# A change to a kernel

A Trainium2 kernel in Tile for eight cores. Each change is traced through the code before it is run; then its result is given, and at the end why.

## The inputs

From the reference program:

~~~python
D_MODEL = 1024
BATCH = 1
SEQ = 512
DEPTH = 2
CHUNK = 64
Q_BLOCK = 128
N_BUCKETS = 32
MAX_DISTANCE = 128
EPS = 1e-6
A_HEADS = D_MODEL // 256
A_QK_DIM = 64
A_V_DIM = 2 * A_QK_DIM
A_WIDTH = A_HEADS * A_V_DIM
CONV_CH = D_MODEL // 2
CONV_WIDTH = 31
EVEN_IN = 3 * A_WIDTH + 2 * CONV_CH
GLA_HEADS = 4
GLA_KEY = D_MODEL // 2
GLA_VAL = D_MODEL
GLA_DK = GLA_KEY // GLA_HEADS
GLA_DV = GLA_VAL // GLA_HEADS
GATE_RANK = 16
GATE_TAU = 16.0
ODD_IN = 2 * GLA_KEY + 2 * GLA_VAL + GATE_RANK
PEER_HEADS = 8
N_KEYS = 128
N_EXPERTS = N_KEYS * N_KEYS
PEER_TOPK = 16
PEER_KEY_DIM = 256
PEER_HALF = PEER_KEY_DIM // 2
TOKEN_BLOCK = 128
kernel_name = "hybrid_diffattn_conformer_gla_peer"
_drawn_inputs = setup_float32
def setup_float32(seed: int = 0) -> dict:
    key = jax.random.key(0)
    ks = iter(jax.random.split(key, 32))
    f32 = jnp.float32
    n_even = (DEPTH + 1) // 2
    n_odd = DEPTH // 2
    def nrm(shape, scale):
        return jax.random.normal(next(ks), shape, f32) * scale
    def gain(shape):
        return 1.0 + nrm(shape, 0.02)
    return {
        "x": nrm((BATCH, SEQ, D_MODEL), 1.0),
        "rel_bias": nrm((N_BUCKETS, A_HEADS), 0.1),
        "ln_mix": gain((DEPTH, D_MODEL)),
        "ln_ffn": gain((DEPTH, D_MODEL)),
        "even_w_in": nrm((n_even, D_MODEL, EVEN_IN), D_MODEL ** -0.5),
        "lam_q1": nrm((n_even, A_QK_DIM), 0.1),
        "lam_k1": nrm((n_even, A_QK_DIM), 0.1),
        "lam_q2": nrm((n_even, A_QK_DIM), 0.1),
        "lam_k2": nrm((n_even, A_QK_DIM), 0.1),
        "subln_g": gain((n_even, A_V_DIM)),
        "conv_w": nrm((n_even, CONV_WIDTH, CONV_CH), CONV_WIDTH ** -0.5),
        "conv_b": nrm((n_even, CONV_CH), 0.02),
        "conv_ln_g": gain((n_even, CONV_CH)),
        "conv_ln_b": nrm((n_even, CONV_CH), 0.02),
        "even_w_out": nrm((n_even, A_WIDTH + CONV_CH, D_MODEL), (A_WIDTH + CONV_CH) ** -0.5),
        "odd_w_in": nrm((n_odd, D_MODEL, ODD_IN), D_MODEL ** -0.5),
        "w_gate2": nrm((n_odd, GATE_RANK, GLA_KEY), GATE_RANK ** -0.5),
        "b_gate2": nrm((n_odd, GLA_KEY), 0.1),
        "gla_norm_g": gain((n_odd, GLA_DV)),
        "odd_w_out": nrm((n_odd, GLA_VAL, D_MODEL), GLA_VAL ** -0.5),
        "peer_w_query": nrm((DEPTH, D_MODEL, PEER_HEADS * PEER_KEY_DIM), D_MODEL ** -0.5),
        "peer_sub_keys": nrm((DEPTH, PEER_HEADS, 2, N_KEYS, PEER_HALF), PEER_HALF ** -0.5),
        "peer_u": nrm((DEPTH, N_EXPERTS, D_MODEL), D_MODEL ** -0.5),
        "peer_v": nrm((DEPTH, N_EXPERTS, D_MODEL), 0.25),
        "ln_final": gain((D_MODEL,)),
    }
def setup_float32(seed=0):
    import zlib
    import numpy as np
    out = dict(_drawn_inputs(seed))
    spreads = {}
    factors = {'lam_q1': 63.302,
     'conv_ln_g': 2.825,
     'conv_ln_b': 3.035,
     'gla_norm_g': 14.551,
     'ln_final': 8.117,
     'ln_ffn': 3.034,
     'subln_g': 2.951}
    for name, (base, spread) in spreads.items():
        noise = np.random.default_rng([zlib.crc32(name.encode()), seed]).standard_normal(out[name].shape)
        drawn = base * np.exp(spread * noise) if base else spread * noise
        out[name] = __import__('jax').numpy.asarray(drawn.astype(out[name].dtype))
    for name, factor in factors.items():
        out[name] = (out[name] * factor).astype(out[name].dtype)
    return out
def setup_inputs():
    return {k: jnp.asarray(v).astype(jnp.bfloat16) for k, v in setup_float32(0).items()}
~~~

## The kernel

This version passes the check below. Parts that the changes do not touch are left out, as marked.

~~~python
import math
import numpy as np
from concourse import bass, mybir
F32 = mybir.dt.float32
F16 = mybir.dt.float16
BF16 = mybir.dt.bfloat16
I32 = mybir.dt.int32
ACT = mybir.ActivationFunctionType
OP = mybir.AluOpType
AX = mybir.AxisListType
RG = [list(range(8))]
C8 = ("core_a", "core_b", "hbm")
C4 = ("core_a", "core_b")
NG = 2
T = 512
GT = T // NG
D = 1024
EPS = 1e-6
def input_shard_spec():
    return {
        "rel_bias": (None, C4),
        "conv_w": (None, None, C8),
# ... lines 23 to 28 stand in the diff
def _bucket(rel):
    nb, me = 16, 8
    ret = np.where(rel > 0, nb, 0)
    n = np.abs(rel)
    nf = np.maximum(n, 1).astype(np.float32)
    large = me + (np.log(nf / np.float32(me)) / np.float32(math.log(16.0)) * np.float32(nb - me)).astype(np.int32)
    large = np.minimum(large, nb - 1)
    return ret + np.where(n < me, n, large)
class _Step:
    __slots__ = ("pe", "dve", "act", "lat", "at", "acq", "rel")
    def __init__(self, pe=0.0, dve=0.0, act=0.0, lat=0.0, at=0.0, acq=(), rel=()):
        self.pe, self.dve, self.act, self.lat, self.at = pe, dve, act, lat, at
        self.acq, self.rel = acq, rel
class _Stream:
    def __init__(self, gen, after=(), t0=0.0, prio=0.0):
        self.gen, self.t0, self.prio = gen, t0, prio
        self.after = [a if isinstance(a, tuple) else (a, 0.0) for a in after]
# ... lines 46 to 48 left out
class _Clock(dict):
    def dma(self, nbytes):
        self["dma"] = max(self["dma"], self["now"] + 1.0) + max(nbytes / 345e3, 0.36)
        return self["dma"] + 1.0
def _weave(streams, clk):
    streams = sorted(streams, key=lambda s: s.prio)
    banks = {t: [0.0, 0.0] for t in ("mm", "tp", "c0", "c1")}
    while True:
# ... lines 57 to 78 left out
        lo = min(b[0] for b in best)
# ... lines 80 to 99 left out
C = _Step
def kernel(tc, ins, outs):
    nc = tc.nc
    V, S, P, G, SY = nc.vector, nc.scalar, nc.tensor, nc.gpsimd, nc.sync
    ET = mybir.EngineType
    clk = _Clock(pe=0.0, dve=0.0, act=0.0, dma=0.0, now=0.0)
    AT = {}
    pid = SY.partition_id()
    p64 = SY.snap(pid * 64)
    p128 = SY.snap(pid * 128)
    hd = SY.snap((pid // 2) * 128)
    from contextlib import ExitStack
    with ExitStack() as es:
        cst = es.enter_context(tc.tile_pool(name="cst", bufs=1))
        one = es.enter_context(tc.tile_pool(name="one", bufs=1))
        two = es.enter_context(tc.tile_pool(name="two", bufs=2))
        pmm = es.enter_context(tc.tile_pool(name="pmm", bufs=2, space=bass.MemoryType.PSUM))
        ptp = es.enter_context(tc.tile_pool(name="ptp", bufs=2, space=bass.MemoryType.PSUM))
        psm = es.enter_context(tc.tile_pool(name="psm", bufs=2, space=bass.MemoryType.PSUM))
        es.enter_context(tc.manual_schedule(engines={ET.PE, ET.Activation, ET.DVE, ET.SP}))
        def coll(out_ap, in_ap, stream, us, **kw):
            with tc.collective(replica_groups=RG, shared_outs=[out_ap], sems=1, stream=stream) as cc:
                (recv,) = cc.sems
                n = cc.remote_dma_broadcast_einops(out_ap, in_ap, remote_sem=recv, **kw)
                cc.wait_inc(recv, n, acquire=[out_ap])
            clk["dma"] = max(clk["dma"], clk["now"] + 0.6) + us
            return clk["dma"] + 0.6
        def bmm(ps):
            return pmm.tile([128, 512], F32, name="mm" + ps, tag="mm")
        def bsm(g, n):
            return psm.tile([128, 512], F32, name=f"c{n}{g}", tag=f"c{g}")
        def const(arr, dt, name, pool=cst, tag=None):
            t = pool.tile(list(arr.shape), dt, name=name, **({"tag": tag} if tag else {}))
            d = nc.inline_tensor(np.ascontiguousarray(arr), name=name + "_c")
            SY.dma_start(t[:], d[:])
            return t
        eye = np.eye(128, dtype=np.float32)
# ... lines 137 to 142 stand in the diff
        SY.dma_start(x_nat[:, 1, :], xv[:, 1, :])
        w_in = ins["even_w_in"][0].rearrange("(k p) c -> p k c", p=128)
        wa = one.tile([128, 8, 384], BF16, name="wa", tag="wab")
        id16 = const(eye.astype(np.float16), F16, "id16")
        grow = one.tile([128, D], BF16, name="grow", tag="utq")
        SY.dma_start(grow[:], ins["ln_mix"][0:1, :].broadcast_to([128, D]))
        oh = np.zeros((32, 640), np.float32)
        oh[_bucket(np.arange(640) - 511), np.arange(640)] = 1.0
        rb = cst.tile([32, 1], BF16, name="rb")
        SY.dma_start(wa[:, :, 0:64], w_in[:, :, bass.ds(p64, 64)])
        SY.dma_start(wa[:, :, 64:128], w_in[:, :, bass.ds(512 + p64, 64)])
        SY.dma_start(rb[:], ins["rel_bias"][:, :])
        oh_t = const(oh.astype(np.float16), F16, "oh", two, "ohB2")
        SY.dma_start(wa[:, :, 128:192], w_in[:, :, bass.ds(1536 + p64, 64)])
        SY.dma_start(wa[:, :, 192:256], w_in[:, :, bass.ds(2048 + p64, 64)])
# ... lines 158 to 187 stand in the diff
        gcw, cbf = gn[:, 16:32], gn[:, 32:33]
        g_ffn = [gn[:, 33:41], gn[:, 41:49]]
        g_fin = gn[:, 49:57]
        g_sub = gn[:, 57:58]
        g_gla = gn[:, 58:60]
        lngh = gn[:, 60:68]
        lnbh = gn[:, 68:76]
        idb = cst.tile([128, 128], BF16, name="idb")
        epst = cst.tile([128, 1], F32, name="epst")
        V.memset(epst[:], EPS)
        ones16 = cst.tile([128, 128], BF16, name="ones16")
        V.memset(ones16[:], 1.0)
        onesc = cst.tile([128, 128], F16, name="onesc")
        V.memset(onesc[:], 1.0 / 1024.0)
        onescb = cst.tile([128, 128], BF16, name="onescb")
        V.memset(onescb[:], 1.0 / 1024.0)
        qT = one.tile([128, T], F16, name="qT", tag="qT")
        kT = one.tile([128, T], F16, name="kT", tag="kT")
# ... lines 206 to 212 stand in the diff
        za = one.tile([32, GT], F16, name="za")
# ... lines 214 to 220 stand in the diff
        ST0 = one.tile([128, 128], F32, name="state0")
        STATE = [None]
        iota4 = cst.tile([128, 128, 4], F16, name="iota4")
# ... lines 224 to 232 stand in the diff
            yield st
            V.tensor_scalar(a.bitcast(I32), x.bitcast(I32), 1, None, OP.logical_shift_right)
            yield st
            V.tensor_scalar(y.bitcast(I32), a.bitcast(I32), -1.0, float(0x5F3759DF), OP.mult, OP.add)
            for _ in range(2):
# ... lines 238 to 243 left out
        ss0 = cst.tile([128, 4], F32, name="ss0")
        r0t = [cst.tile([128, 3, 2], F32, name=f"r0t{g}") for g in range(NG)]
# ... lines 246 to 257 left out
        def st_vec():
            yield C(pe=0.1, lat=0.2, at=AT["gp"], acq=("tp",))
            tp = ptp.tile([128, 8, 128], BF16, name="tpg", tag="tp")
            P.transpose(tp[:, 0, 0:33], gpb[0][:, :], idb[0:33, 0:33])
            yield C(dve=0.15, rel=("tp",))
# ... lines 263 to 266 left out
        def st_late():
            yield C(pe=0.1, lat=0.2, at=AT["gp1"], acq=("tp",))
            tp = ptp.tile([128, 8, 128], BF16, name="tpg", tag="tp")
# ... lines 270 to 285 left out
        def st_m(g):
# ... lines 287 to 306 left out
            tps = []
            for j in range(2):
                yield C(pe=0.9, lat=0.2, acq=("tp",))
                tp = ptp.tile([128, 8, 128], F16, name="tpx", tag="tp")
                tps.append(tp)
                for k in range(8):
                    P.transpose(tp[:, k, :], xg[j][:, k * 128:(k + 1) * 128], id16[:])
                yield C(dve=0.0 if j else 0.6, act=0.9 if j else 0.0, lat=0.0 if j else -0.6, rel=("tp",))
                if j:
                    S.copy(hT[g][:, :, j * 128:j * 128 + 128], tp[:])
                else:
                    V.tensor_copy(hT[g][:, :, j * 128:j * 128 + 128], tp[:])
        def st_bias():
            yield C(act=0.2, at=AT["rb"])
            rbb = cst.tile([32, 128], F16, name="rbb")
            S.copy(rbb[:], rb[:].broadcast_to([32, 128]))
            yield C(pe=0.6, lat=0.1, acq=("c0", "c1"))
            frow = one.tile([128, 640], F16, name="frow", tag="gr1")
            for i, (lo, hi) in enumerate(((0, 512), (512, 640))):
                fps = bsm(i, "f")
                P.matmul(fps[:, 0:hi - lo], rbb[:], oh_t[:, lo:hi], start=True, stop=True)
                if i == 0:
                    fp0 = fps
            yield C(act=0.7, rel=("c0", "c1"))
            S.copy(frow[:, 0:512], fp0[:])
            S.copy(frow[:, 512:640], fps[:, 0:128])
# ... lines 333 to 345 stand in the diff
            for g in range(NG):
                yield C(pe=0.4, lat=0.2, at=AT["xo"], acq=("tp",))
                tp = ptp.tile([128, 8, 128], BF16, name="tpo", tag="tp")
                for k in range(8):
                    P.transpose(tp[:, k, 0:32], xo[:, g, k * 128:(k + 1) * 128], idb[0:32, 0:32])
                yield C(act=0.3, rel=("tp",))
                S.copy(XT[g][:], tp[:, :, 0:32])
        def st_ap(g):
            h = hT[g]
            c0 = g * GT
            yield C(pe=1.6, lat=0.2, acq=("mm",))
            ps = bmm("a")
            for k in range(8):
                P.matmul(ps[:, 0:256], wa[:, k, 0:128], h[:, k, :], start=k == 0, stop=k == 7)
            yield C(dve=0.33, act=0.26, rel=("mm",))
            V.tensor_scalar_mul(qT[0:64, c0:c0 + GT], ps[0:64, 0:256], 0.125)
            S.copy(kT[0:64, c0:c0 + GT], ps[64:128, 0:256])
            yield C(pe=1.6, lat=0.2, acq=("mm",))
            ps = bmm("a")
            for k in range(8):
                P.matmul(ps[:, 0:256], wa[:, k, 128:256], h[:, k, :], start=k == 0, stop=k == 7)
            th = one.tile([64, GT], F32, name="th", tag="gt")
            yield from sigm(th[:], ps[64:128, 0:256], 0.26)
            yield C(dve=0.7, rel=("mm",))
            V.tensor_tensor(ub[0:64, 30 + c0:30 + c0 + GT], ps[0:64, 0:256], th[:], OP.mult)
            V.tensor_copy(ub[64:128, 29 + c0:29 + c0 + GT], ub[0:64, 30 + c0:30 + c0 + GT])
            yield C(pe=1.6, lat=0.2, acq=("mm",))
# ... lines 373 to 389 left out
        def st_as(g, jl):
# ... lines 391 to 406 left out
            rz = two.tile([128, 1], F32, name="rz")
# ... lines 408 to 410 left out
            tp = ptp.tile([128, 4, 128], F16, name="tpp", tag="tp")
# ... lines 412 to 422 left out
        def st_ax(g):
            yield C()
            rcv = one.tile([128, 8, 64], F16, name=f"rcvA{g}", tag=f"rcvA{g}")
# ... lines 426 to 430 left out
        def norm(g, gn_, out_dt, act=True):
            x = XT[g]
            yield C(act=0.3)
            sq = one.tile([128, 8, 32], BF16, name=f"nsq{g}", tag=f"sq{g}")
# ... lines 435 to 451 left out
            xn = one.tile([128, 8, 32], out_dt, name=f"xn{g}", tag=f"xn{g}")
            V.tensor_tensor(xn[:], xg[:], y.unsqueeze(1).broadcast_to([128, 8, 32]), OP.mult)
            XN[g] = xn
        def st_ga(g, kmajor=False):
            yield C()
            ag = one.tile([128, 8, 8, 32], F16, name=f"ag{g}", tag=f"ag{g}")
            AG[g] = ag
            xn = XN[g]
# ... lines 460 to 474 left out
        def st_b1(g):
            rcv = RA[g]
# ... lines 477 to 480 left out
            sq = one.tile([128, 128], BF16, name=f"bsq{g}", tag=f"bsq{g}")
# ... lines 482 to 494 left out
        def st_b2(g):
            rcv = RA[g]
# ... lines 497 to 511 left out
            pv = bsm(g, "b")
# ... lines 513 to 536 left out
        SRC, SK, UTN = [None] * 16, [None], [0, 0]
        def paced(items):
            for tile_of, src, nbytes, note, cond in items:
                while cond is not None and not cond():
                    yield C(at=clk["now"] + 0.3)
                yield C(dve=0.07, at=max(clk["dma"] - 1.6, 0.0))
                dst, corner = tile_of()
                V.memset(corner, 0.0)
                SY.dma_start(dst, src)
                a = clk.dma(nbytes)
                if note:
                    note(a)
        def it_u(l, i0, n, tag):
            out, h = [], []
            for i in range(0, n, 2):
                def tile_of(i=i):
                    if i == 0:
                        h.append(one.tile([128, n, D], BF16, name="ust", tag=tag))
                    return h[0][:, i:i + 2, :], h[0][:, i, 0:1]
                def note(a, i=i):
                    for j in range(i, i + 2):
                        SRC[i0 + j] = (h[0][:, j, :], a)
                out.append((tile_of, ins["peer_u"][l, (i0 + i) * 128:(i0 + i + 2) * 128, :].rearrange("(i p) d -> p i d", p=128),
                            2 ** 19, note, None))
            return out
        def it_w(dst, src, n=2):
            out = []
            for k in range(0, 8, n):
                def tile_of(k=k):
                    if dst[0] is None:
                        dst[0] = one.tile([128, 8, D], BF16, name="wo", tag="wo")
# ... lines 568 to 603 stand in the diff
            tp = ptp.tile([128, 8, 128], BF16, name="tpu", tag="tp")
            for k in range(8):
                P.transpose(tp[:, k, :], src[:, k * 128:(k + 1) * 128], idb[:])
            yield C(act=0.0 if dve else 0.9, dve=0.6 if dve else 0.0, lat=-0.9, rel=("tp",))
            if dve:
                V.tensor_copy(dst, tp[:])
            else:
                S.copy(dst, tp[:])
        def st_ut(l, lo=0, hi=16):
            if lo == 0:
                UT[0] = one.tile([128, 8, 2048], BF16, name="ut", tag="utq")
            for i in range(lo, hi):
                while SRC[i] is None:
                    yield C(at=clk["now"] + 0.3)
                yield from transposes(UT[0][:, :, i * 128:(i + 1) * 128], *SRC[i])
# ... lines 619 to 665 stand in the diff
            V.scalar_tensor_tensor(sx.bitcast(I32), sc[:].rearrange("p (s n) -> p s n", n=128).bitcast(I32), -128,
                                   iotn[:].unsqueeze(1).broadcast_to([128, 4, 128]), OP.bitwise_and, OP.bitwise_or)
            v16 = one.tile([128, 2, 2, 16], F32, name="v16")
            sy = sxy[:, 1]
# ... lines 670 to 680 left out
            yield from top16([v16[:, s // 2, s % 2, :] for s in range(4)], [sx[:, s, :] for s in range(4)],
# ... lines 682 to 684 left out
            V.tensor_scalar(ix[:], v16[:].bitcast(I32), 127, None, OP.bitwise_and)
            cand = one.tile([128, 2, NCAND], F32, name="cand")
            code = one.tile([128, 2, NCAND], F32, name="code")
            def grid(src, dst):
                o = 0
                for a, n, b in SEG:
                    V.tensor_tensor(dst[:, :, o:o + n * b].rearrange("p h (a b) -> p h a b", b=b),
                                    src[:, :, 0, a:a + n].unsqueeze(3).broadcast_to([128, 2, n, b]),
                                    src[:, :, 1, 0:b].unsqueeze(2).broadcast_to([128, 2, n, b]), OP.add)
# ... lines 694 to 701 left out
            yield from top16([c16[:, h, :] for h in hs], [cand[:, h, :] for h in hs], [ctmp[:, h, :] for h in hs], 54)
            yield C(dve=0.2, lat=0.1)
            e = one.tile([128, 2, NCAND], F32, name="e")
            V.tensor_tensor(e[:], cand[:], c16[:, :, 0:1].broadcast_to([128, 2, NCAND]), OP.subtract)
# ... lines 706 to 722 left out
            V.tensor_reduce(z[:], ctmp[:], AX.X, OP.add)
            m16 = one.tile([128, 32], F32, name="m16")
            yield from top16([m16[:, h * 16:h * 16 + 16] for h in hs], [code[:, h, :] for h in hs],
                             [ctmp[:, h, :] for h in hs], 54)
# ... lines 727 to 751 stand in the diff
                return jf[:, i, lo * 4:(lo + n) * 4].rearrange("p (b t) -> p b t", t=4).unsqueeze(2).broadcast_to([128, n, 128, 4])
            gs = one.tile([128, 8, 16, 32], F16, name="gs", tag="t8")
            for b0 in range(0, 8, 2):
                yield C(dve=1.8, lat=0.2)
                A = two.tile([128, 2, 128, 4], F16, name="ohA", tag="ohA")
                B = two.tile([128, 2, 128, 4], F16, name="ohB", tag="ohB2")
                io = iota4[:].unsqueeze(1).broadcast_to([128, 2, 128, 4])
                V.tensor_tensor(A[:], io, tb(0, b0, 2), OP.is_equal)
                V.tensor_tensor(B[:], io, tb(1, b0, 2), OP.is_equal)
                V.tensor_tensor(B[:], B[:], tb(2, b0, 2), OP.mult)
                for b in range(2):
                    yield C(pe=0.3, lat=0.2, acq=(f"c{g}",))
                    pg = bsm(g, "g")
                    for t in range(4):
                        P.matmul(pg[:, t * 128:(t + 1) * 128], B[:, b, :, t], A[:, b, :, t], start=True, stop=True)
                    t0 = (b0 + b) * 4
                    yield C(act=0.48, lat=-0.5, rel=(f"c{g}",))
                    S.copy(gs[:, :, :, t0:t0 + 4].rearrange("p s i t -> p t (s i)"), pg[:].rearrange("p (t c) -> p t c", t=4))
            yield C()
            gr = one.tile([128, 8, 16, 32], F16, name=f"gr{g}", tag=f"gr{g}")
            GR[g] = gr
            yield C(at=coll(gr[:].rearrange("p r i t -> p r (i t)"), gs[:].rearrange("p r i t -> p r (i t)"), f"g{g}", 2.95,
# ... lines 774 to 779 stand in the diff
                while UTN[l] < i0 + 2:
                    yield C(at=clk["now"] + 0.3)
                ut = UT[0]
                for i in range(2):
                    yield C(pe=1.05, acq=() if i else ("mm",))
                    if i == 0:
                        ps = bmm("u")
                    for k in range(8):
                        P.matmul(ps[:, i * 256:(i + 1) * 256], ut[:, k, (i0 + i) * 128:(i0 + i + 1) * 128], ag[:, :, k, :],
                                 start=k == 0, stop=k == 7)
                yield C(act=0.48, lat=-0.5, rel=("mm",))
                S.activation(co[:, i0:i0 + 2, :], ps[:].rearrange("p (i t) -> p i t", i=2), ACT.Gelu_apprx_tanh)
        def st_gate(g):
            co, gr = CO[g], GR[g]
            for i in range(0, 16, 2):
# ... lines 795 to 831 stand in the diff
            V.tensor_tensor(XT[g][:], ps[:, 0:256].rearrange("p (k t) -> p k t", t=32), XT[g][:], OP.add)
        def st_lg():
            w2 = ins["odd_w_in"][0].rearrange("(k p) c -> p k c", p=128)
            wb = one.tile([128, 8, 528], BF16, name="wb", tag="wab")
            WB[0] = wb
            out = []
            for o, w, so in ((512, 16, 3072), (128, 128, 512 + hd), (256, 128, 1024 + p128), (384, 128, 2048 + p128), (0, 128, hd)):
                out.append((lambda o=o, w=w: (wb[:, :, o:o + w], wb[:, 0, o:o + 1]),
                            w2[:, :, bass.ds(so, w)], 2 ** 19 if w > 16 else 2 ** 18, None, None))
            tri = np.zeros((128, 128), np.float32)
            cind = np.zeros((128, 2), np.float32)
# ... lines 843 to 846 left out
            yield from paced(out + it_c(tri_t, tri.astype(np.float16), "tri") + it_c(cind_t, cind.astype(np.float16), "cind"))
            SY.dma_start(wg2[0:16, :], ins["w_gate2"][0])
            SY.dma_start(wg2[16:17, :], ins["b_gate2"][:, :])
        def st_lw():
            yield from paced(it_w(WO1, ins["odd_w_out"][0]))
        def st_c1(g):
            if g == 0:
                S.preload_act_table_set(LNEXP)
            yield from reduce(g)
            yield from norm(g, g_mix[1], F16, g == 0)
            yield from st_ga(g, kmajor=True)
        RG_ = [None] * NG
        def st_g(g):
            wb, ag = WB[0], AG[g]
# ... lines 861 to 925 left out
            sh = one.tile([128, 4, 128], F16, name="gsh")
# ... lines 927 to 963 left out
            snd = one.tile([128, 8, 48], F32, name=f"sndG{g}", tag=f"snd{g}")
# ... lines 965 to 971 left out
            rcv = one.tile([128, 8, 48], F32, name=f"rcvG{g}", tag=f"rcvA{g}")
# ... lines 973 to 975 left out
        def st_h(g):
            rcv = RG_[g]
# ... lines 978 to 998 left out
        def st_f(g):
# ... lines 1000 to 1007 left out
            sq = one.tile([128, 8, 32], BF16, name=f"nsq{g}", tag=f"sq{g}")
            S.activation(sq[:], x[:], ACT.Square)
            yield C(pe=0.9, lat=-0.6, acq=("tp", f"c{g}"))
            tp = ptp.tile([128, 8, 128], BF16, name="tpy", tag="tp")
# ... lines 1012 to 1020 left out
            else:
                yield C(dve=0.1, lat=0.1, rel=(f"c{g}",))
                V.tensor_scalar(m, ps[0:32, 0:1], 1.0 / D, EPS, OP.mult, OP.add)
                yield from rsqrt(m, y, a, b)
            yield C(act=0.5, dve=0.5, rel=("tp",))
            yo = [two.tile([32, 512], BF16, name="yo", tag="ohA") for _ in range(2)]
            tv = tp[0:32, :, :].rearrange("p k d -> p (k d)")
            S.activation(yo[0][:], tv[:, 0:512], ACT.Copy, scale=y)
            V.tensor_scalar(yo[1][:], tv[:, 512:1024], y, None, OP.mult)
            for h in range(2):
                ya = one.tile([32, 8, 512], BF16, name=f"ya{g}{h}", tag=("wo", "utq", "co0", "t8")[2 * g + h])
                coll(ya[:], yo[h][:], f"g{g}", 0.75, repeat="R t d -> S t R d")
                SY.dma_start(outs[0][0, g * GT:(g + 1) * GT, h * 512:(h + 1) * 512].rearrange("(r t) d -> t r d", t=32), ya[:])
        def K(gen, *after, t0=0.0, prio=0.0):
            s = _Stream(gen, after, t0, prio)
            streams.append(s)
            return s
# ... lines 1038 to 1044 left out
        ac = [K(st_ac(g), *ap[:g + 1], vec, t0=14, prio=0.6 + g) for g in range(2)]
        own = K(st_own(), bias, prio=1.8)
        late = K(st_late(), bias, prio=1.8)
        ax = [K(st_ax(g), *as_[g], ac[g]) for g in range(2)]
        b1 = [K(st_b1(g), ax[g], late, own, prio=2 + g) for g in range(2)]
# ... lines 1050 to 1088 stand in the diff
                b3 = [K(st_h(g), gg[g], lw, prio=2 + g) for g in range(2)]
            else:
                for g in range(2):
                    K(st_f(g), v[g], prio=2 + g)
        _weave(streams, clk)
~~~

## The check

Each version is built for the chip and then run in the instruction-level simulator with its race detector on. The run must end, and the outputs must be finite and agree with the reference within bounds. A version can fail by a data race, a semaphore race, a deadlock, NaN or inf, wrong values, a read of memory that it has not written, or a refusal by the build. The simulator fills memory that was never written with NaN and refuses most reads of bytes that still belong to an earlier tile. Tile gives a tile its slot at its first write; tiles of one tag take their slots in the order in which the code first writes them, while other ready work may be reordered; a deadlock over slots is found when the kernel is built. The race detector takes semaphore waits and drains, with what follows from them, as order. Queue order serves between TensorE's matmuls and transposes, except in the row-tile case below; on another engine it does not order a compute instruction's write after an earlier compute instruction's read, whatever the distance. It also counts as data races, when nothing orders them, two engines on one PSUM bank and 32-partition quadrant, reads included; two matmuls from different row tiles of one tiling mode into one bank and quadrant; and two Pool instructions in which different Q7 cores both read or both write the same 16 partitions, the cores being counted from each operand's start partition. A wait on an engine's compute instruction covers its earlier compute instructions. Most reads of SBUF or PSUM bytes last written under another tensor's name are refused, padding included.

## Change 1, to the kernel above

~~~diff
--- before.py
+++ after.py
@@ -23,6 +23,8 @@
         "conv_b": (None, C8),
         "w_gate2": (None, None, C4),
         "b_gate2": (None, C4),
+        "peer_w_query": (None, None, C8),
+        "peer_sub_keys": (None, C8, None, None, None),
         "peer_u": (None, C8, None),
         "peer_v": (None, C8, None),
     }
@@ -137,6 +139,14 @@
         GELU = "gelu_apprx_tanh_and_others"
         LNEXP = "natural_log_exp_and_others"
         S.preload_act_table_set(LNEXP)
+        gp = [one.tile([n, 128], F16, name=f"gp{i}", tag=f"sq{i}") for i, n in enumerate((33, 43))]
+        gpb = [t[:].bitcast(BF16) for t in gp]
+        V.memset(gp[0][:], 0.0)
+        cvw = ins["conv_w"][0]
+        G.dma_start(gpb[0][16:31, :], cvw[0:30, :].rearrange("(k o) c -> k (o c)", o=2))
+        G.dma_start(gpb[0][31:32, 0:64], cvw[30:31, :])
+        G.dma_start(gpb[0][32:33, :].rearrange("r (i c) -> r i c", i=2), ins["conv_b"][0:1, :].unsqueeze(1).broadcast_to([1, 2, 64]))
+        G.dma_start(gpb[0][0:16, :], ins["ln_mix"].rearrange("l (k p) -> (l k) p", p=128))
         x_nat = one.tile([128, 4, D], BF16, name="x_nat", tag="t8")
         xv = ins["x"][0].rearrange("(t p) d -> p t d", p=128)
         SY.dma_start(x_nat[:, 0, :], xv[:, 0, :])
@@ -158,30 +168,22 @@
         SY.dma_start(wa[:, :, 256:384], w_in[:, :, bass.ds(1024 + hd, 128)])
         SY.dma_start(x_nat[:, 2, :], xv[:, 2, :])
         SY.dma_start(x_nat[:, 3, :], xv[:, 3, :])
-        gp = [one.tile([n, 128], F16, name=f"gp{i}", tag=f"sq{i}") for i, n in enumerate((33, 43))]
-        gpb = [t[:].bitcast(BF16) for t in gp]
-        V.memset(gp[0][:], 0.0)
-        cvw = ins["conv_w"][0]
-        SY.dma_start(gpb[0][16:31, :], cvw[0:30, :].rearrange("(k o) c -> k (o c)", o=2))
-        SY.dma_start(gpb[0][31:32, 0:64], cvw[30:31, :])
-        SY.dma_start(gpb[0][32:33, :].rearrange("r (i c) -> r i c", i=2), ins["conv_b"][0:1, :].unsqueeze(1).broadcast_to([1, 2, 64]))
-        SY.dma_start(gpb[0][0:16, :], ins["ln_mix"].rearrange("l (k p) -> (l k) p", p=128))
         i2 = const(np.tile(np.concatenate([np.eye(64), np.eye(64)], 0), (1, 2)).astype(np.float16), F16, "i2")
         xo = one.tile([32, 2, D], BF16, name="xo", tag="gr0")
         lamt = cst.tile([128, 4, 64], BF16, name="lamt")
+        G.dma_start(gpb[1][0:16, :], ins["ln_ffn"].rearrange("l (k p) -> (l k) p", p=128))
+        for r0, src, n in ((16, ins["ln_final"][:], 8), (24, ins["subln_g"][0], 1), (25, ins["gla_norm_g"][0], 2)):
+            G.dma_start(gpb[1][r0:r0 + n, :], src.rearrange("(k p) -> k p", p=128))
+        for n in ("conv_ln_g", "conv_ln_b"):
+            r0 = 27 if n == "conv_ln_g" else 35
+            G.dma_start(gpb[1][r0:r0 + 8, :].rearrange("r (i c) -> r i c", i=2),
+                         ins[n][0].rearrange("(r c) -> r c", c=64).unsqueeze(1).broadcast_to([8, 2, 64]))
+        for i, k in enumerate(["lam_q1", "lam_k1", "lam_q2", "lam_k2"]):
+            G.dma_start(lamt[:, i, :], ins[k][0:1, :].broadcast_to([128, 64]))
         def loads_late():
-            SY.dma_start(gpb[1][0:16, :], ins["ln_ffn"].rearrange("l (k p) -> (l k) p", p=128))
-            for r0, src, n in ((16, ins["ln_final"][:], 8), (24, ins["subln_g"][0], 1), (25, ins["gla_norm_g"][0], 2)):
-                SY.dma_start(gpb[1][r0:r0 + n, :], src.rearrange("(k p) -> k p", p=128))
-            for n in ("conv_ln_g", "conv_ln_b"):
-                r0 = 27 if n == "conv_ln_g" else 35
-                SY.dma_start(gpb[1][r0:r0 + 8, :].rearrange("r (i c) -> r i c", i=2),
-                             ins[n][0].rearrange("(r c) -> r c", c=64).unsqueeze(1).broadcast_to([8, 2, 64]))
             for g in range(NG):
                 SY.dma_start(xo[:, g, :], ins["x"][0, bass.ds(SY.snap(pid * 32 + g * GT), 32), :])
-            for i, k in enumerate(["lam_q1", "lam_k1", "lam_q2", "lam_k2"]):
-                SY.dma_start(lamt[:, i, :], ins[k][0:1, :].broadcast_to([128, 64]))
-        AT.update(x0=3.0, x1=3.8, x2=10.6, x3=11.4, rb=7.0, gp=12.5, bt=14.0, gp1=20.0, xo=21.0, lam=22.0)
+        AT.update(x0=3.0, x1=3.8, x2=10.6, x3=11.4, rb=7.0, gp=8.5, bt=13.0, gp1=14.0, xo=19.0, lam=17.0)
         clk["dma"] = 12.0
         gn = cst.tile([128, 76], F32, name="gn")
         g_mix = [gn[:, 0:8], gn[:, 8:16]]
@@ -206,7 +208,7 @@
         V.memset(qT[:], 0.0)
         V.memset(kT[:], 0.0)
         vv = one.tile([128, 4, 128], F16, name="vv", tag="vv")
-        ub = one.tile([128, 544], F16, name="ub")
+        ub = one.tile([128, 544], F16, name="ub", tag="gt2")
         V.memset(ub[:], 0.0)
         wg2 = cst.tile([32, 128], BF16, name="wg2")
         V.memset(wg2[:], 0.0)
@@ -214,7 +216,7 @@
         V.memset(za[:], 1.0)
         V.tensor_copy(idb[:], id16[:])
         nlam = cst.tile([128, 1], F32, name="nlam")
-        bt = cst.tile([128, 512], F16, name="bt")
+        bt = one.tile([128, 512], F16, name="bt", tag="gsh")
         diag = one.tile([128, 16, 128], BF16, name="diag", tag="sxy")
         hT = [one.tile([128, 8, GT], F16, name=f"hT{g}", tag=f"ag{g}") for g in range(NG)]
         XT = [one.tile([128, 8, 32], F32, name=f"XT{g}") for g in range(NG)]
@@ -224,9 +226,10 @@
         iotn = cst.tile([128, 128], I32, name="iotn")
         tri_t = cst.tile([128, 128], F16, name="tri")
         cind_t = cst.tile([128, 2], F16, name="cind")
-        skT = one.tile([128, 16, 128], BF16, name="skT")
-        WQ, VT, UT, WB, WO1 = [None], [None], [None], [None], [None]
-        RA, XN, AG, RQ, JF, GR, CO, RV = ([None] * NG for _ in range(8))
+        spread = cst.tile([16, 240], F16, name="spread")
+        skT = one.tile([128, 2, 128], BF16, name="skT")
+        WQ, VT, UT, WB, WO1 = [None], [None, None], [None], [None], [None]
+        RA, XN, AG, RQ, JF, GR, CO, RV, RR = ([None] * NG for _ in range(9))
         def rsqrt(x, y, a, b):
             w = x.shape[-1] / 960.0
             st = C(dve=0.07 + w, lat=0.1)
@@ -333,13 +336,13 @@
             skew = nc.dram_tensor("skew", [129 * 641], F16)
             SY.dma_start(skew[0:128 * 641].rearrange("(p n) -> p n", n=641)[:, 0:640], frow[:])
             SY.dma_start(bt[:], skew[0:128 * 640].rearrange("(p n) -> p n", n=640)[:, 127:639])
-            clk["dma"] = 12.8
+            clk["dma"] = 12.5
             for k in range(3):
                 for tile_of, src, nbytes, note, _ in it_u(0, 2 * k, 2, f"wv{k}"):
                     SY.dma_start(tile_of()[0], src)
                     note(clk.dma(nbytes))
             loads_late()
-            clk["dma"] += 0.8
+            clk["dma"] += 0.4
             yield C(dve=0.1, at=AT['bt'])
             V.memset(bt[0:64, 448:512], -60000.0)
         def st_own():
@@ -568,36 +571,22 @@
                     return dst[0][:, k:k + n, :], dst[0][:, k, 0:1]
                 out.append((tile_of, src.rearrange("(k p) c -> p k c", p=128)[:, k:k + n, :], n * 2 ** 18, None, None))
             return out
-        def it_wq(l, ks=range(8), cond=None):
-            wv = ins["peer_w_query"][l].rearrange("(k p) c -> p k c", p=128)
-            out = []
-            for k in ks:
-                def tile_of(k=k):
-                    if k == 0:
-                        WQ[0] = []
-                    wq = one.tile([128, 2048], BF16, name="wq", tag=f"wv{k}")
-                    WQ[0].append(wq)
-                    return wq[:], wq[:, 0:1]
-                def note(a):
-                    AT["wq"] = a
-                out.append((tile_of, wv[:, k, :], 2 ** 19, note, cond and (lambda k=k: cond(k))))
-            return out
-        def it_sk(l):
-            out, h = [], []
-            for b in range(2):
-                def tile_of(b=b):
-                    if b == 0:
-                        h.append(one.tile([128, 16, 128], BF16, name="sk"))
-                    return h[0][:, 8 * b:8 * b + 8, :], h[0][:, 8 * b, 0:1]
-                def note(a):
-                    SK[0] = (h[0], a)
-                out.append((tile_of, ins["peer_sub_keys"][l].rearrange("h s n d -> n (h s) d")[:, 8 * b:8 * b + 8, :], 2 ** 19, note, None))
-            return out
+        def it_wq(l):
+            def wq_of():
+                WQ[0] = one.tile([128, 8, 256], BF16, name="wq")
+                return WQ[0][:], WQ[0][:, 0, 0:1]
+            def sk_of():
+                SK[0] = one.tile([128, 2, 128], BF16, name="sk")
+                return SK[0][:], SK[0][:, 0, 0:1]
+            def note(a):
+                AT["sk"] = a
+            return [(wq_of, ins["peer_w_query"][l].rearrange("(k p) c -> p k c", p=128), 2 ** 19, None, None),
+                    (sk_of, ins["peer_sub_keys"][l, 0].rearrange("s n d -> n s d"), 2 ** 17, note, None)]
         def it_c(t, arr, name):
             d = nc.inline_tensor(np.ascontiguousarray(arr), name=name + "_c")
             return [(lambda: (t[:], t[:].rearrange("p a b -> p (a b)")[:, 0:1] if len(t.shape) == 3 else t[:, 0:1]), d[:], 2 ** 17, None, None)]
         def st_load1(part):
-            yield from paced((it_sk(1) if part == 0 else []) + it_u(1, 4 * part, 4, ("t8", "co0", "gr0", "t8")[part]))
+            yield from paced(it_u(1, 4 * part, 4, ("us", "co0", "t8", "us")[part]))
         def transposes(dst, src, at):
             dve = clk["act"] > clk["dve"] - 0.2
             yield C(pe=0.6, lat=0.2, at=at, acq=("tp",))
@@ -619,47 +608,49 @@
                 SRC[i] = None
                 UTN[l] = i + 1
         def st_sk():
-            for b in range(2):
-                sk, at = SK[0]
-                yield from transposes(skT[:, b * 8:b * 8 + 8, :], sk[:, b * 8:b * 8 + 8, :].rearrange("p s d -> p (s d)"), at)
+            yield C(pe=0.2, lat=0.2, at=AT["sk"], acq=("tp",))
+            tp = ptp.tile([128, 8, 128], BF16, name="tps", tag="tp")
+            for p in range(2):
+                P.transpose(tp[:, p, :], SK[0][:, p, :], idb[:])
+            yield C(act=0.26, rel=("tp",))
+            S.copy(skT[:], tp[:, 0:2, :])
+        PEND = []
         def st_lv(l):
             pv = ins["peer_v"][l].rearrange("(i p) c -> p i c", p=128)
-            VT[0] = []
+            VT[l] = []
             out = []
             for k in range(8):
                 def tile_of(k=k):
                     v = one.tile([128, 8, 256], BF16, name="vt", tag=f"wv{k}")
-                    VT[0].append([v, 0.0])
+                    VT[l].append([v, 0.0])
                     return v[:], v[:, 0, 0:1]
                 def note(a, k=k):
-                    VT[0][k][1] = a
+                    VT[l][k][1] = a
+                def cond(k=k):
+                    return k // 2 * 2 in PEND if l else UTN[0] >= 2 * k + 2
                 h = k % 2
-                out.append((tile_of, pv[:, 8 * h:8 * h + 8, (k // 2) * 256:(k // 2) * 256 + 256], 2 ** 19, note, None))
+                out.append((tile_of, pv[:, 8 * h:8 * h + 8, (k // 2) * 256:(k // 2) * 256 + 256], 2 ** 19, note, cond))
             yield from paced(out)
         def st_rq(g):
-            wq = WQ[0]
-            xn = XN[g]
-            q = one.tile([128, 16, 32], F16, name=f"rq{g}", tag="kT" if g else "qT")
+            wq, ag = WQ[0], AG[g]
+            q = one.tile([128, 2, GT], F16, name=f"rq{g}", tag="kT" if g else "qT")
             RQ[g] = q
-            for h in range(2):
-                yield C(pe=1.75, lat=0.2, at=AT["wq"], acq=() if h else (f"c{g}",))
-                if h == 0:
+            for p in range(2):
+                yield C(pe=1.05, lat=0.1, acq=() if p else (f"c{g}",))
+                if p == 0:
                     pq = bsm(g, "q")
-                for c in range(8 * h, 8 * h + 8):
-                    for k in range(8):
-                        P.matmul(pq[:, c * 32:(c + 1) * 32], wq[k][:, c * 128:(c + 1) * 128], xn[:, k, :],
-                                 start=k == 0, stop=k == 7)
-                yield C(act=0.26, lat=-0.2, rel=(f"c{g}",) if h else ())
-                S.copy(q[:, 8 * h:8 * h + 8, :], pq[:, 256 * h:256 * h + 256].rearrange("p (c t) -> p c t", t=32))
+                for k in range(8):
+                    P.matmul(pq[:, p * 256:(p + 1) * 256], wq[:, k, p * 128:(p + 1) * 128], ag[:, :, k, :], start=k == 0, stop=k == 7)
+            yield C(act=0.48, lat=0.1, rel=(f"c{g}",))
+            S.copy(q[:], pq[:].rearrange("p (c t) -> p c t", t=GT))
         def st_rs(g):
             q = RQ[g]
-            yield C(pe=0.45, lat=0.2, acq=(f"c{g}",))
+            yield C(pe=0.3, lat=0.2, acq=(f"c{g}",))
             sc = bsm(g, "sc")
-            for h in range(8):
+            for j in range(2):
                 for p in range(2):
-                    s = (h % 2) * 2 + p
-                    P.matmul(sc[32 * (h // 2):32 * (h // 2) + 32, s * 128:(s + 1) * 128], q[:, 2 * h + p, :],
-                             skT[:, 2 * h + p, :], start=True, stop=True)
+                    s = 2 * j + p
+                    P.matmul(sc[:, s * 128:(s + 1) * 128], q[:, p, j * 128:(j + 1) * 128], skT[:, p, :], start=True, stop=True)
             yield C(dve=0.6, lat=0.1, rel=(f"c{g}",))
             sxy = one.tile([128, 2, 4, 128], F32, name="sxy", tag="sxy")
             sx = sxy[:, 0]
@@ -727,25 +718,41 @@
             yield C(dve=1.2, lat=0.1)
             rz = one.tile([128, 2], F32, name="rzr")
             V.reciprocal(rz[:], z[:])
-            mT = one.tile([128, 32], F32, name="mT")
-            V.transpose(mT[:], m16[:])
-            rzb = one.tile([128, 2, 16], F32, name="rzb")
-            V.tensor_scalar(rzb[:], rz[:].unsqueeze(2).broadcast_to([128, 2, 16]), 1e-6, None, OP.mult)
+            V.tensor_scalar(rz[:], rz[:], 1e-6, None, OP.mult)
             mi = one.tile([128, 32], I32, name="mi")
-            V.tensor_copy(mi[:], mT[:])
-            zT = one.tile([128, 32], F32, name="zT")
-            V.transpose(zT[:], rzb[:].rearrange("p h k -> p (h k)"))
+            V.tensor_copy(mi[:], m16[:])
             dec = one.tile([128, 3, 32], I32, name="dec")
+            V.tensor_scalar(dec[:, 2, :], mi[:], 1023, None, OP.bitwise_and)
             V.tensor_scalar(dec[:, 0, :], mi[:], 17, None, OP.logical_shift_right)
             V.tensor_scalar(dec[:, 1, :], mi[:], 10, 127, OP.logical_shift_right, OP.bitwise_and)
-            V.tensor_scalar(dec[:, 2, :], mi[:], 1023, None, OP.bitwise_and)
+            gu = one.tile([128, 32], F32, name="gu")
+            V.tensor_copy(gu[:], dec[:, 2, :])
+            jd = one.tile([128, 3, 2, 16], F16, name="jd")
+            V.tensor_copy(jd[:, 0:2, :, :], dec[:, 0:2, :].rearrange("p l (j k) -> p l j k", j=2))
+            V.tensor_tensor(gu[:], gu[:], gu[:], OP.mult)
+            V.tensor_tensor(jd[:, 2, :, :], gu[:].rearrange("p (j k) -> p j k", j=2), rz[:].unsqueeze(2).broadcast_to([128, 2, 16]), OP.mult)
+            yield C(pe=0.5, lat=0.2, acq=("tp",))
+            tp = ptp.tile([128, 8, 128], F16, name="tpr", tag="tp")
+            for l in range(3):
+                for j in range(2):
+                    P.transpose(tp[0:16, 2 * l + j, :], jd[:, l, j, :], id16[:])
+            yield C(act=0.75, rel=("tp",))
+            sr = one.tile([16, 8, 3, 32], F16, name="sr", tag=f"snd{g}")
+            S.copy(sr[:].rearrange("p s l t -> p l s t"), tp[0:16, 0:6, :].rearrange("p (l j) (q t) -> p l (j q) t", l=3, t=32))
+            yield C()
+            rr = one.tile([16, 8, 96], F16, name=f"rr{g}", tag=f"rcvA{g}")
+            RR[g] = rr
+            yield C(at=coll(rr[:], sr[:].rearrange("p s l t -> p s (l t)"), f"g{g}", 0.4, rearrange="R p S c -> S p R c"))
+        def st_rj(g):
+            rr = RR[g]
+            yield C(pe=0.3, lat=0.2, acq=(f"c{g}",))
+            pj = bsm(g, "j")
+            for h in range(8):
+                P.matmul(pj[:, 0:96], spread[:, 112 - 16 * h:240 - 16 * h], rr[:, h, :], start=h == 0, stop=h == 7)
+            yield C(act=0.2, rel=(f"c{g}",))
             jf = one.tile([128, 3, 32], F16, name=f"jf{g}")
             JF[g] = jf
-            V.tensor_copy(jf[:, 0:2, :], dec[:, 0:2, :])
-            gu = one.tile([128, 32], F32, name="gu")
-            V.tensor_copy(gu[:], dec[:, 2, :])
-            V.tensor_tensor(gu[:], gu[:], gu[:], OP.mult)
-            V.tensor_tensor(jf[:, 2, :], gu[:], zT[:], OP.mult)
+            S.copy(jf[:], pj[:, 0:96].rearrange("p (l t) -> p l t", t=32))
         def st_rg(g):
             jf = JF[g]
             def tb(i, lo, n):
@@ -774,6 +781,8 @@
                             rearrange="R p S c -> S p R c"))
         def st_u(g, l):
             ag = AG[g]
+            while UTN[l] < 8 * l:
+                yield C(at=clk["now"] + 0.3)
             co = one.tile([128, 16, GT], F16, name=f"co{g}", tag=f"co{g}")
             CO[g] = co
             for i0 in range(0, 16, 2):
@@ -795,37 +804,34 @@
                 yield C(dve=0.6)
                 cv = co[:, i:i + 2, :].rearrange("p i (r t) -> p i r t", t=32)
                 V.tensor_tensor(cv, cv, gr[:, :, i:i + 2, :].rearrange("p r i t -> p i r t"), OP.mult)
-        PEND = []
-        def st_lq1():
-            yield from paced(it_wq(1, cond=lambda k: k // 2 * 2 in PEND))
-        def st_v(g, nxt=None):
-            co = CO[g]
+        def st_v(g, l):
+            co, vt = CO[g], VT[l]
             snd = one.tile([128, 8, 8, 32], F16, name="sndV", tag="sndV")
             rcv = one.tile([128, 8, 8, 32], F16, name=f"rcvV{g}", tag=f"gr{g}")
             RV[g] = rcv
             for k0 in range(0, 8, 2):
                 for kk in range(2):
                     for h in range(2):
-                        yield C(pe=1.05, at=VT[0][k0 + h][1], acq=() if kk or h else ("mm",))
+                        yield C(pe=1.05, at=vt[k0 + h][1], acq=() if kk or h else ("mm",))
                         if kk == 0 and h == 0:
                             ps = bmm("v")
                         for i in range(8 * h, 8 * h + 8):
-                            P.matmul(ps[:, kk * 256:(kk + 1) * 256], VT[0][k0 + h][0][:, i - 8 * h, kk * 128:(kk + 1) * 128], co[:, i, :],
+                            P.matmul(ps[:, kk * 256:(kk + 1) * 256], vt[k0 + h][0][:, i - 8 * h, kk * 128:(kk + 1) * 128], co[:, i, :],
                                      start=i == 0, stop=i == 15)
                 yield C(act=0.48, lat=-0.5, rel=("mm",))
                 S.copy(snd[:, :, k0:k0 + 2, :].rearrange("p s k t -> p k s t"), ps[:].rearrange("p (k s t) -> p k s t", k=2, t=32))
-                if nxt is not None:
+                if g == 1:
                     PEND.append(k0)
                 if k0 >= 4:
                     lo, hi = (0, 6) if k0 == 4 else (6, 8)
-                    a = coll(rcv[:, :, lo:hi, :].rearrange("p r k t -> p r (k t)"), snd[:, :, lo:hi, :].rearrange("p r k t -> p r (k t)"),
+                    AT[f"v{g}{lo}"] = coll(rcv[:, :, lo:hi, :].rearrange("p r k t -> p r (k t)"), snd[:, :, lo:hi, :].rearrange("p r k t -> p r (k t)"),
                              f"g{g}", 1.1 if lo == 0 else 0.4, rearrange="R p S c -> S p R c")
-            yield C(at=a)
         def reduce(g):
-            yield C(pe=1.05, lat=0.2, acq=(f"c{g}",))
             rcv = RV[g]
-            ps = bsm(g, "r")
             for lo, hi in ((0, 6), (6, 8)):
+                yield C(pe=0.13 * (hi - lo), lat=0.2 if lo else 0.0, at=AT[f"v{g}{lo}"], acq=() if lo else (f"c{g}",))
+                if lo == 0:
+                    ps = bsm(g, "r")
                 for r in range(8):
                     P.matmul(ps[:, lo * 32:hi * 32], id16[:], rcv[:, r, lo:hi, :].rearrange("p k t -> p (k t)"), start=r == 0, stop=r == 7)
             yield C(dve=0.34, lat=0.1, rel=(f"c{g}",))
@@ -1050,39 +1056,40 @@
         b2 = [K(st_b2(g), ax[g], late, own, prio=2 + g) for g in range(2)]
         ia = np.broadcast_to(np.arange(128, dtype=np.float16)[None, :, None], (128, 128, 4))
         ib = np.broadcast_to(np.arange(128, dtype=np.int32)[None, :], (128, 128))
+        ic = (np.arange(240)[None, :] == 112 + np.arange(16)[:, None]).astype(np.float16)
         ld0 = K(paced([i for k in range(3, 8) for i in it_u(0, 2 * k, 2, f"wv{k}")] + it_w(wo0, ins["even_w_out"][0])), bias, prio=0.01)
-        lq = K(paced(it_wq(0, cond=lambda k: UTN[0] >= 2 * k + 2)), ld0, prio=0.01)
-        lsk = K(paced(it_c(iota4, ia, "ia") + it_c(iotn, ib, "ib") + it_sk(0)), lq, prio=0.01)
+        lq = K(paced(it_wq(0) + it_c(iotn, ib, "ib") + it_c(iota4, ia, "ia") + it_c(spread, ic, "ic")), ld0, prio=0.01)
         b3 = [K(st_b3(g), b1[g], b2[g], ld0, prio=2 + g) for g in range(2)]
         ut = K(st_ut(0), bias, prio=3.5)
-        sk = K(st_sk(), lsk, prio=5)
         uts = []
         for l in range(2):
             ga = [K(st_ga(g), b3[g], prio=0) for g in range(2)]
-            rq = [K(st_rq(g), b3[g], lq, prio=4) for g in range(2)]
+            sk = K(st_sk(), lq, prio=4)
+            rq = [K(st_rq(g), ga[g], lq, prio=4) for g in range(2)]
             rs = [K(st_rs(0), rq[0], sk, prio=5)]
-            rg = [K(st_rg(0), rs[0], *uts, prio=5)]
+            rg = [K(st_rg(0), K(st_rj(0), rs[0], prio=4), *uts, prio=5)]
             rs.append(K(st_rs(1), rq[1], rs[0], prio=6))
-            rg.append(K(st_rg(1), rs[1], rg[0], prio=6))
-            lv = K(st_lv(l), rq[0], rq[1], prio=0.01)
+            rg.append(K(st_rg(1), K(st_rj(1), rs[1], prio=4), rg[0], prio=6))
+            if l == 0:
+                lv = K(st_lv(0), lq, prio=0.02)
             u = [K(st_u(g, l), ga[g], prio=8 + g) for g in range(2)]
             if l == 0:
                 lg = K(st_lg(), ap[0], ap[1], lv, prio=0.02)
                 lw = K(st_lw(), b3[0], b3[1], lg, prio=0.02)
             gate = [K(st_gate(g), u[g], rg[g], prio=5.5 + g) for g in range(2)]
-            v = [K(st_v(0), gate[0], lv, prio=7)]
-            v.append(K(st_v(1, 1 if l == 0 else None), gate[1], v[0], prio=7.5))
+            v = [K(st_v(0, l), gate[0], lv, prio=7)]
+            v.append(K(st_v(1, l), gate[1], v[0], prio=7.5))
             if l == 0:
-                lq = K(st_lq1(), v[0], prio=0.03)
+                lq = K(paced(it_wq(1)), lw, rq[0], rq[1], prio=0.03)
+                lv = K(st_lv(1), v[0], lq, prio=0.05)
                 c1 = [K(st_c1(g), v[g], prio=2 + g) for g in range(2)]
-                ld = [K(st_load1(0), rg[1], rs[1], prio=0.04)]
+                ld = [K(st_load1(0), lq, prio=0.04)]
                 ld.append(K(st_load1(1), v[0], ld[0], prio=0.04))
-                ld.append(K(st_load1(2), c1[0], ld[1], prio=0.04))
+                ld.append(K(st_load1(2), rg[1], ld[1], prio=0.04))
                 for i in range(4):
                     if i == 3:
                         ld.append(K(st_load1(3), uts[0], ld[2], prio=0.04))
                     uts.append(K(st_ut(1, 4 * i, 4 * i + 4), u[0], u[1], ld[i], *uts[-1:], prio=7.9))
-                sk = K(st_sk(), ld[0], rs[0], rs[1], prio=9)
                 ut = uts[3]
                 gg0 = K(st_g(0), c1[0], lg, prio=2)
                 gg = [gg0, K(st_g(1), c1[1], gg0, prio=3)]
~~~

### Trace

1. The diff in order.
- Specs: `peer_w_query` and `peer_sub_keys` become sharded eight ways.
- `gp`/`gpb` loads move up and go through `G.dma_start`, as do `lamt` and the `gpb[1]` rows. `AT` times change.
- `ub` takes tag `gt2`, `bt` takes tag `gsh`, `skT` shrinks to [128, 2, 128], and `spread` and `RR` appear.
- `it_wq`/`it_sk` become one loader for `wq` and `sk`. `st_load1` uses tags `us`, `co0`, `t8`, `us`.
- `st_sk`, `st_lv`, `st_rq` and `st_rs` are rewritten, `st_rs` with tags `snd{g}` and `rcvA{g}`, and `st_rj` is new. `st_u` gains a wait, and `st_v`/`reduce` split the arrival times.
- The stream graph changes: `sk`, `lq`, `lv` and `ld` get new predecessors.

2. Shards: 2048/8 gives 256 query columns, and 8/8 gives one head per core. `wq` [128, 8, 256] and `sk` [128, 2, 128] match `ins["peer_sub_keys"][l, 0]` as n, s, d. Shapes agree.

3. Are all `gpb` rows written before `P.transpose`? Tile 0 is memset, then rows 0–15, 16–30, 31 (half) and 32 are loaded. Tile 1 has rows 0–15, 16–23, 24, 25–26, 27–34 and 35–42, each 128 wide, 27–34 and 35–42 because i=2 repeats 64 columns. All 43 are covered. Plain DMAs from GpSimd into SBUF are legal by the Trainium skill's DMA page, and Tile supplies the waits.

4. `st_rq`: for p=0 and 1, columns 0–255 and 256–511 of one bank, eight matmuls each. The p=1 `start` clears written-bits over the bank, but the p=0 group is already complete, so its data stays. `q` is 2·256·2 = 1024 bytes, equal to the `qT` slot.

5. `st_rs`: j=0 fills columns 0–255 with p=0,1 and j=1 fills 256–511. Row is the token in block j. The later indices `s // 2` and `s % 2` then mean block and half. `m16` holds block j at 16j, and `rz` is per block. Consistent.

6. The decode: six transposes of [128, 16] give `tp[0:16, 2l+j, :]`, F16 output with an even count, inside one 2 KiB bank. The regroup `(j q)` has strides 128 and 32 with q=4, so it merges to a step of 32. Destination s = 4j+q owns 32 tokens, which agrees with `xo` at `pid * 32`. `sr` is 8·3·32·2 = 1536 bytes, like `sndG`.

7. `st_rj`: `spread[k, x]` is 1 at x = 112+k. For h=0 the slice starts at 112, so column k is hit. For h=3 it starts at 64 and column 48+k is hit. For h=7 it starts at 0 and column 112+k is hit. `jf` row 16h+k equals the old row 32·(h//2)+16·(h%2)+k. Start at h=0 covers all 128 partitions. Values up to 127 are exact in F16.

8. Slots. Does `vt` on `wv{k}` come after the readers of `ust`? For l=0, `UTN[0] >= 2 * k + 2`: k=0 needs 2, k=3 needs 8, k=7 needs 16, all after the transposes. For l=1, k=0,1 need 0 in `PEND`, and k=6,7 need 6, appended after the matmuls of group 1. `VT[l]` keeps the lists apart. Closed.

9. `us`: part 0 is read by `uts[0]`, and part 3 waits for it. `co0`: part 1 follows `v[0]`, and the next `co0` waits for `UTN[1] >= 8`. `t8`: part 2 follows `rg[1]`, and the next `gs` waits for `*uts`. `ut` follows both `u`. `bt` and `ub` are replaced in or after streams behind attention; the line using `gt2` is left out.

10. `wq`: the second tile is written by `lq` after `rq[0], rq[1]`, the readers of the first. Closed by `K(paced(it_wq(1)), lw, rq[0], rq[1], prio=0.03)`.

11. `reduce` takes `AT["v{g}0"]` and `AT["v{g}6"]`, both set before `st_v` ends. The two column groups are complete one after the other. Closed.

12. Removed waits. The old layer-1 line was `sk = K(st_sk(), ld[0], rs[0], rs[1], prio=9)`. The new one, inside the loop, is `sk = K(st_sk(), lq, prio=4)`. `skT` is a single tile, allocated once, and both layers' `st_sk` write it by `S.copy(skT[:], tp[:, 0:2, :])`. Who makes layer 0's `st_rs(1)` read it before layer 1 overwrites it? `rs[1]` waits for `rq[1], rs[0]`. Layer 1's `sk` waits for `lq`, whose predecessors are `lw`, `rq[0]` and `rq[1]`. `lw` waits for `b3` and `lg`. None names `rs[0]` or `rs[1]`. Tile's dependencies follow emission order, so an early overwrite is no race: `st_rs(1)` would simply read layer 1's keys.

13. Does the weave emit it early? Times from the clock, after `b3[1]`: `lw` issues four items of 2^19 bytes, about 1.5 each, so 6; `wq` adds 1.5 and `sk` 0.4, then 1.0. With the `st_ga` collectives on the same DMA clock, `AT["sk"]` lies roughly 10–15 after `b3[1]`. `rs[1]` must wait for the whole of `st_rs(0)`: matmuls, three `top16` calls, two candidate grids, a reduce, the decode, transposes and, newly, the collective's arrival as the last yield. That is perhaps 15 after `rq[0]`, which itself needs the gather plus over 2 of PE time. `st_sk` at priority 4 precedes priority 6. So the overwrite probably falls before group 1's score matmuls. The weave's selection lines and several `st_rs` steps are left out, so this is an estimate, not a count.

14. Consequence: layer 0, group 1 would score queries against layer 1's sub-keys on every core. The expert choice for 256 tokens would be wrong, with all numbers finite.

15. Space: new `wq` 4096, `us` 8192, `spread` 480, `jd` 192; gone are 3584 each of `skT` and `sk`, about 1 KiB each of `bt` and `ub`, and under 0.5 KiB of small tiles. Net growth is about 3 KiB; the total cannot be formed.

16. Ranking: the layout, spread and slot changes close. The open place is the lost `rs[0], rs[1]` predecessors of the second `st_sk`. It turns on the weave's timing, and the estimate leans toward overwriting, so finite wrong values are the likeliest failure.

Verdict before the run: it gives wrong values (chance of passing: 42 in 100).

### Result

The version passed the check.

## Why change 1 passed

A near version deadlocked:

~~~text
concourse.bass_interp.DeadlockException: Deadlock detected!
Tile co0_2439 (needed by I-2555, InstActivation from kernel.py::798) is waiting for a slot of tag 'co0' (without tag= or offset=, a tile's tag is its name) of pool 'one' (bufs=1); all of that tag's slots are held by ust_1989.
Tile mmgq_2606 (needed by I-2607, InstMatmult from kernel.py::876) is waiting for a slot of tag 'mm' of pool 'pmm' (bufs=2); all of that tag's slots are held by mmu_2523, mmu_2556.
If the tiles on a line above must be live at the same time, raise bufs= for their tag or give some of them another tag.
[cut]
~~~

From that version to this one:

~~~diff
--- before.py
+++ after.py
@@ -587,5 +587,5 @@
             return [(lambda: (t[:], t[:].rearrange("p a b -> p (a b)")[:, 0:1] if len(t.shape) == 3 else t[:, 0:1]), d[:], 2 ** 17, None, None)]
         def st_load1(part):
-            yield from paced(it_u(1, 4 * part, 4, ("us", "t8", "co0", "us")[part]))
+            yield from paced(it_u(1, 4 * part, 4, ("us", "co0", "t8", "us")[part]))
         def transposes(dst, src, at):
             dve = clk["act"] > clk["dve"] - 0.2
@@ -782,4 +782,6 @@
         def st_u(g, l):
             ag = AG[g]
+            while UTN[l] < 8 * l:
+                yield C(at=clk["now"] + 0.3)
             co = one.tile([128, 16, GT], F16, name=f"co{g}", tag=f"co{g}")
             CO[g] = co
@@ -1083,6 +1085,6 @@
                 c1 = [K(st_c1(g), v[g], prio=2 + g) for g in range(2)]
                 ld = [K(st_load1(0), lq, prio=0.04)]
-                ld.append(K(st_load1(1), rg[1], ld[0], prio=0.04))
-                ld.append(K(st_load1(2), v[0], ld[1], prio=0.04))
+                ld.append(K(st_load1(1), v[0], ld[0], prio=0.04))
+                ld.append(K(st_load1(2), rg[1], ld[1], prio=0.04))
                 for i in range(4):
                     if i == 3:
~~~

The place most easily broken is slot `co0`, which layer 1's `ust` part and both layers' `co0` tiles share. In this version `st_load1(1)` takes tag `co0` and starts after `v[0]`, so layer 0's `co0` has had its reads by `st_v(0)` written first. Layer 1's `st_u(0, 1)` may take the slot only once the `ust` is transposed: part 1 holds source tiles 4 to 7, and `while UTN[l] < 8 * l:` holds `st_u` until `UTN[1]` reaches 8. `UTN[l] = i + 1` follows each tile's transposes, so the transposes of all four tiles are already in the instruction order.

The near version lacked that wait and put `co0` on part 2, tiles 8 to 11. Without it, `st_u` needs only `UTN[l] >= 2` for its first pair. Its Gelu into `co0` could precede transposes of tiles 8 to 11 in program order. The message fits: `co0_2439`, needed by an `InstActivation`, waits for a slot held by `ust_1989`, while the matmul that writes `mmgq_2606` waits for an `mm` slot, both of which are held by `mmu` tiles of `st_u`. Only `P.transpose` reads that `ust`, so the transposes still missing must stand behind the `mmgq` matmul in TensorE's program order; the cut message does not name them.

The second `st_sk` also keeps right values: the run passed.

On a chip. No chip run of this version is shown, and a pass in the simulator leaves that open.

The trace in hindsight. Step 12 is right that an early overwrite would be no race and that no printed predecessor excludes it. Step 13 went wrong where it says "the overwrite probably falls before group 1's score matmuls", a forecast from a guessed clock; step 14's consequence did not occur, and step 16 and the verdict rest on that forecast. The printed graph gives an order: layer 1's `lq` waits for `lw` and passes through `paced`, and `st_sk` for `at=AT["sk"]`. But `rs[1]` is indeed not among its predecessors, so the graph alone does not close it; the run does. Step 13 also left out `lg`: `lw` waits for `lg`, whose five weight items and two constants run after `lv`, itself eight items, all one by one on the DMA clock. Counting them could have moved the estimated overwrite later.

Step 9 did close the real risk by `UTN[1] >= 8`, yet in half a line, without asking what a smaller count would do. Step 8 says k=0 needs `UTN[0]` of 2 and k=7 needs 16, which recounts correctly.

To carry over. When a load borrows a slot that a later stage of the same woven schedule also takes, check that the count that stage waits for before its first write covers the last source tile the slot holds.
